# A change to a kernel

A Trainium2 kernel in raw Bass. Each change is traced through the code before it is run; then its result is given, and at the end why.

## The inputs

From the reference program:

~~~python
D_MODEL = 1024
BATCH = 1
SEQ = 256
DEPTH = 2
CHUNK = 64
POOL_WIDTH = D_MODEL // 4
POOL_WINDOWS = (2, 4, 8, 16)
POOL_GROUPS = len(POOL_WINDOWS)
POOL_GROUP_DIM = POOL_WIDTH // POOL_GROUPS
CONV_WIDTH = D_MODEL // 4
CONV_KERNEL = 31
ATTN_HEADS = 8
HEAD_DIM = 64
ATTN_WIDTH = ATTN_HEADS * HEAD_DIM
N_BRANCH = 3
Q_BLOCK = 128
D_FF = 2816
N_EXPERTS = 8
TOP_K = 2
D_FF_EXPERT = 3584
EPS = 1e-6
N_DENSE = (DEPTH + 1) // 2
N_MOE = DEPTH // 2
OFF_POOL = 0
OFF_CONV = OFF_POOL + POOL_WIDTH
OFF_Q = OFF_CONV + 2 * CONV_WIDTH
OFF_K = OFF_Q + ATTN_WIDTH
OFF_V = OFF_K + ATTN_WIDTH
OFF_F = OFF_V + ATTN_WIDTH
OFF_G = OFF_F + ATTN_HEADS
IN_COLS = OFF_G + N_BRANCH * D_MODEL
kernel_name = "hybrid_pool_conv_fox_moe_trunk"
_drawn_inputs = setup_inputs
def setup_inputs(seed: int = 0) -> dict:
    key = jax.random.key(seed)
    ks = jax.random.split(key, 32)
    L, D = DEPTH, D_MODEL
    nrm = lambda k, shape, fan_in: jax.random.normal(k, shape, jnp.float32) * (fan_in ** -0.5)
    gain = lambda k, shape: 1.0 + 0.05 * jax.random.normal(k, shape, jnp.float32)
    small = lambda k, shape: 0.02 * jax.random.normal(k, shape, jnp.float32)
    return {
        "x": jax.random.normal(ks[0], (BATCH, SEQ, D), jnp.float32),
        "g_mix": gain(ks[1], (L, D)),
        "w_in": nrm(ks[2], (L, D, IN_COLS), D),
        "b_gate": small(ks[3], (L, N_BRANCH * D)),
        "b_forget": jax.random.uniform(ks[4], (L, ATTN_HEADS), jnp.float32, 1.0, 6.0),
        "pool_w": nrm(ks[5], (L, POOL_GROUPS, POOL_GROUP_DIM, POOL_GROUP_DIM), POOL_GROUP_DIM),
        "pool_scale": gain(ks[6], (L, POOL_WIDTH)),
        "conv_w": nrm(ks[7], (L, CONV_KERNEL, CONV_WIDTH), CONV_KERNEL),
        "conv_b": small(ks[8], (L, CONV_WIDTH)),
        "conv_ln_g": gain(ks[9], (L, CONV_WIDTH)),
        "conv_ln_b": small(ks[10], (L, CONV_WIDTH)),
        "q_norm_g": gain(ks[11], (L, HEAD_DIM)),
        "k_norm_g": gain(ks[12], (L, HEAD_DIM)),
        "w_br_pool": nrm(ks[13], (L, POOL_WIDTH, D), POOL_WIDTH),
        "w_br_conv": nrm(ks[14], (L, CONV_WIDTH, D), CONV_WIDTH),
        "w_br_attn": nrm(ks[15], (L, ATTN_WIDTH, D), ATTN_WIDTH),
        "w_out": nrm(ks[16], (L, D, D), D),
        "g_ffn": gain(ks[17], (L, D)),
        "ffn_w1": nrm(ks[18], (N_DENSE, D, D_FF), D),
        "ffn_w3": nrm(ks[19], (N_DENSE, D, D_FF), D),
        "ffn_w2": nrm(ks[20], (N_DENSE, D_FF, D), D_FF),
        "router_w": nrm(ks[21], (N_MOE, D, N_EXPERTS), D),
        "exp_w1": nrm(ks[22], (N_MOE, N_EXPERTS, D, D_FF_EXPERT), D),
        "exp_w3": nrm(ks[23], (N_MOE, N_EXPERTS, D, D_FF_EXPERT), D),
        "exp_w2": nrm(ks[24], (N_MOE, N_EXPERTS, D_FF_EXPERT, D), D_FF_EXPERT),
    }
def setup_inputs(seed=0):
    import zlib
    import numpy as np
    out = dict(_drawn_inputs(seed))
    spreads = {}
    factors = {'b_gate': 2.678, 'conv_ln_b': 2.748, 'k_norm_g': 3.007}
    for name, (base, spread) in spreads.items():
        noise = np.random.default_rng([zlib.crc32(name.encode()), seed]).standard_normal(out[name].shape)
        drawn = base * np.exp(spread * noise) if base else spread * noise
        out[name] = __import__('jax').numpy.asarray(drawn.astype(out[name].dtype))
    for name, factor in factors.items():
        out[name] = (out[name] * factor).astype(out[name].dtype)
    return out
~~~

## The kernel

This version passes the check below. Parts that the changes do not touch are left out, as marked.

~~~python
from contextlib import ExitStack
import numpy as np
import concourse.bass as bass
from concourse import mybir
F32 = mybir.dt.float32
F32R = mybir.dt.float32r
I32 = mybir.dt.int32
U32 = mybir.dt.uint32
ALU = mybir.AluOpType
ACT = mybir.ActivationFunctionType
AX_X = mybir.AxisListType.X
P = 128
D = 1024
KC = D // P
S = 256
TT = S // P
# ... lines 17 to 27 left out
EXTRA_JOBS = 3
# ... lines 29 to 79 left out
def trunk(nc, xt, consts, params, w_in, w_br_pool, w_br_conv, w_br_attn, w_out,
          ffn_w1, ffn_w3, ffn_w2, exp_w1, exp_w3, exp_w2, out):
    with ExitStack() as ctx:
# ... lines 83 to 167 left out
        tmp8 = sb("tmp8", [P, TT, 8])
        cnt = sb("cnt", [P, 6, 8])
        over = sb("over", [P, EXTRA_JOBS, 8])
        jobs = sb("jobs", [P, 3, TT, 12])
# ... lines 172 to 232 left out
        def _(sp):
# ... lines 234 to 291 left out
            njobs = sp.value_load(jobi[0:1, 12:13], min_val=EXPERTS, max_val=EXPERTS + EXTRA_JOBS)
# ... lines 293 to 300 left out
        def _(pool):
            for l in range(DEPTH):
# ... lines 303 to 306 left out
                for m in range(4):
                    pool.wait_ge(s["unit_used_dve"], len(DVE_UNITS) * l + DVE_UNITS.index(25 + m) + 1)
                    dst = hf[:, 2 * m:2 * m + 2, :]
                    nc.gpsimd.tensor_tensor(dst, dst, gate[:, 8 + 2 * m:8 + 2 * m + 2, :],
                                            ALU.add).then_inc(s["two_merged"], 1)
# ... lines 312 to 318 left out
        def _(act):
# ... lines 320 to 508 left out
            def experts():
# ... lines 510 to 586 left out
                njobs = act.value_load(jobi[0:1, 12:13], min_val=EXPERTS, max_val=EXPERTS + EXTRA_JOBS)
# ... lines 588 to 612 left out
        def _(dve):
            steps = [0]
            def step(ins):
                ins.then_inc(s["dve_step"], 1)
                steps[0] += 1
            def stepped():
                dve.wait_ge(s["dve_step"], steps[0])
# ... lines 620 to 622 left out
            def norm(nn):
# ... lines 624 to 631 left out
                for k in range(KC):
                    if nn == 0 and k == 4:
                        small_low(0)
                    nc.vector.scalar_tensor_tensor(
                        out=hf[:, k, :], in0=xT[:, k, :], scalar=A(nn // 2, (A_GMIX, A_GFFN)[nn % 2] + k),
                        in1=rinv[:, 0:S], op0=ALU.mult, op1=ALU.mult).then_inc(s["norm_h"], 1)
# ... lines 638 to 640 left out
            def x_scaled_low(nn, m):
                dve.wait_ge(s["xg_high"], 4 * nn + m + 1)
                for k in (2 * m, 2 * m + 1):
                    ins = nc.vector.scalar_tensor_tensor(
                        out=yL[:, k, :], in0=xT[:, k, :], scalar=A(nn // 2, (A_GMIX, A_GFFN)[nn % 2] + k),
                        in1=yH[:, k, :].bitcast(F32), op0=ALU.mult, op1=ALU.subtract)
                ins.then_inc(s["xg_low"], 1)
            def mixer(l):
# ... lines 649 to 652 left out
                step(nc.vector.memset(zp[:, :, 0:PAD], 0.0))
# ... lines 654 to 657 left out
                def run_taps(n):
                    for c, k in taps[tapped[0]:tapped[0] + n]:
                        tapped[0] += 1
                        w = A(l, A_CONVW + c * TAPS + k)
                        if k == 0:
                            step(nc.vector.tensor_scalar(cv[:, c, :], zp[:, c, 0:S], w, A(l, A_CONVB + c), ALU.mult, ALU.add))
                            continue
                        dve.wait_ge(s["dve_step"], steps[0] - (k < TAPS - 1))
                        ins = nc.vector.scalar_tensor_tensor(out=cv[:, c, :], in0=zp[:, c, k:k + S], scalar=w,
                                                             in1=cv[:, c, :], op0=ALU.mult, op1=ALU.add)
                        if k < TAPS - 1:
                            step(ins)
                        else:
                            ins.then_inc(s["ln_taps"], 1)
                def head_max(h):
                    dve.wait_ge(s["scores"], 8 * l + h + 1)
                    for t, (a, z) in enumerate(((0, 128), (128, 384))):
                        nc.vector.tensor_reduce(negmax[:, h % 2, t:t + 1], bank[4 + h % 2][:, a:z], AX_X, ALU.max,
                                                negate=True).then_inc(s["max_done"], 1)
                def head_norm(h):
                    dve.wait_ge(s["exp_done"], 2 * (8 * l + h) + 2)
                    step(nc.vector.reciprocal(pinv[:, h % 2, :], psum_[:, h % 2, :]))
                    stepped()
                    for t, (a, z) in enumerate(((0, 128), (128, 384))):
                        nc.vector.tensor_scalar(prob[:, h % 2, a:z], prob[:, h % 2, a:z], pinv[:, h % 2, t:t + 1],
                                                None, ALU.mult).then_inc(s["prob_done"], 1)
                def branch(u):
# ... lines 685 to 689 left out
                    ins = nc.vector.scalar_tensor_tensor(out=to, in0=g, scalar=1.0, in1=fold(bank[UNIT_BANK[u]][:], 2),
                                                         op0=ALU.add, op1=ALU.mult)
                    ins.then_inc(s["unit_used_dve"], 1)
                    if br == 2:
                        dve.wait_ge(s["unit_used_dve"], len(DVE_UNITS) * l + DVE_UNITS.index(u) + 1)
                        dve.wait_ge(s["two_merged"], 4 * l + m + 1)
                        nc.vector.tensor_tensor(dst, dst, g, ALU.add).then_inc(s["merged"], 1)
                def residual(u):
                    m = u - 33
                    unit_ready(dve, l, u)
                    if m == 0:
                        step(nc.vector.tensor_tensor(xT[:, 1, :], xT[:, 1, :], bank[4][:, S:2 * S], ALU.add))
                        stepped()
                        nc.vector.tensor_tensor(xT[:, 0, :], xT[:, 0, :], bank[UNIT_BANK[u]][:, 0:S],
                                                ALU.add).then_inc(s["unit_used_dve"], 1)
                        return
                    nc.vector.tensor_tensor(xT[:, 2 * m:2 * m + 2, :], xT[:, 2 * m:2 * m + 2, :],
                                            fold(bank[UNIT_BANK[u]][:], 2), ALU.add).then_inc(s["unit_used_dve"], 1)
                def merged_low(m):
                    dve.wait_ge(s["merged_high"], 4 * l + m + 1)
                    nc.vector.scalar_tensor_tensor(
                        out=hL[:, 2 * m:2 * m + 2, :], in0=hf[:, 2 * m:2 * m + 2, :], scalar=0.5,
                        in1=hH[:, 2 * m:2 * m + 2, :].bitcast(F32), op0=ALU.mult,
# ... lines 713 to 717 left out
                for n in range(3, MIX_PIECES):
# ... lines 719 to 721 left out
                    if n == 14:
                        dve.wait_ge(s["pool_lin"], l + 1)
                        for c in range(2):
                            ins = nc.vector.tensor_scalar(yf[:, c, :], bank[3][:, c * S:c * S + S], A(l, A_PSCALE + c),
                                                          None, ALU.mult)
# ... lines 727 to 735 left out
                    if n == 20:
                        dve.wait_ge(s["ln_mean"], l + 1)
                        for c in range(CONVC):
                            nc.vector.scalar_tensor_tensor(out=cv[:, c, :], in0=bank[3][:, 0:S], scalar=-1.0 / 256,
                                                           in1=cv[:, c, :], op0=ALU.mult, op1=ALU.add).then_inc(s["ln_zc"], 1)
                    if n == 22:
                        dve.wait_ge(s["ln_root"], l + 1)
                        step(nc.vector.reciprocal(rinv[:, 0:S], rt[:, 0:S]))
                        stepped()
                        for c in range(CONVC):
                            step(nc.vector.scalar_tensor_tensor(out=cv[:, c, :], in0=cv[:, c, :], scalar=A(l, A_LNG + c),
                                                                in1=rinv[:, 0:S], op0=ALU.mult, op1=ALU.mult))
                        stepped()
                        for c in range(CONVC):
                            nc.vector.tensor_scalar(cv[:, c, :], cv[:, c, :], A(l, A_LNB + c), None,
                                                    ALU.add).then_inc(s["ln_v"], 1)
                    if n == 23:
                        y_low_attn(2)
                        dve.wait_ge(s["ln_th"], l + 1)
                        step(nc.vector.scalar_tensor_tensor(out=cs[:], in0=cs[:], scalar=1.0, in1=cv[:],
                                                            op0=ALU.add, op1=ALU.mult))
                        stepped()
                        nc.vector.tensor_scalar(yf[:], cs[:], 0.5, None, ALU.mult).then_inc(s["y_full"], 1)
# ... lines 759 to 779 left out
                    if n == 5:
                        dve.wait_ge(s["f_logits"], l + 1)
                        step(nc.vector.tensor_tensor(
                            fg[:, 0, :].rearrange("p (t h) -> p t h", t=TT), bank[3][:, 256:272].rearrange("p (t h) -> p t h", t=TT),
                            A(l, A_BF, 8).unsqueeze(1).to_broadcast([P, TT, HEADS]), ALU.add))
                        stepped()
                        nc.vector.scalar_tensor_tensor(out=fg[:, 1, :], in0=fg[:, 0, :], scalar=-1.0, in1=fg[:, 0, :],
                                                       op0=ALU.mult, op1=ALU.max).then_inc(s["f_soft"], 1)
                        nc.vector.tensor_scalar(fg[:, 4, :], fg[:, 0, :], 0.0, None, ALU.min).then_inc(s["f_soft"], 1)
                    split_low(dve, b + n)
                    if n == 6:
                        dve.wait_ge(s["unit_used_act"], len(ACT_UNITS) * l + ACT_UNITS.index(3) + 1)
                        step(nc.vector.tensor_scalar(cs[:], cs[:], 0.5, 0.5, ALU.mult, ALU.add))
                        stepped()
                        nc.vector.tensor_tensor(zp[:, :, PAD:], cs[:], fold(bank[UNIT_BANK[2]][:], 2),
                                                ALU.mult).then_inc(s["unit_used_dve"], 1)
                        dve.wait_ge(s["unit_used_dve"], len(DVE_UNITS) * l + 1)
                    if 8 <= n <= 11:
                        u = n - 4
                        dve.wait_ge(s["qk_root"], 4 * l + u - P_Q + 1)
                        step(nc.vector.reciprocal(rinv[:], rt[:]))
                        stepped()
                        nc.vector.scalar_tensor_tensor(
                            out=qk[:, 2 * (u - P_Q):2 * (u - P_Q) + 2, :], in0=fold(bank[UNIT_BANK[u]][:], 2),
                            scalar=A(l, A_QG if u < P_K else A_KG), in1=fold(rinv[:], 2),
                            op0=ALU.mult, op1=ALU.mult).then_inc(s["unit_used_dve"], 1)
                    if n == 9:
# ... lines 807 to 812 left out
                        nc.vector.tensor_tensor(sel8[:], ident[:, 0:8], ident[:, 32:40],
                                                ALU.add).then_inc(s["head_rows"], 1)
# ... lines 815 to 829 left out
            def dense():
                norm(1)
                def block_steps(par_, before, last=False, first=False):
                    if last:
                        dve.wait_ge(s["d_low"], before)
                    if first:
                        both = rinv[:, 0:S].unsqueeze(1).to_broadcast([P, 2, S])
                        dve.wait_ge(s["used"], DENSE0 + 2)
                        for m, b in enumerate((0, 2)):
                            at = slice(m * S, m * S + S)
                            nc.vector.tensor_tensor(sl[:, at], bank[b][:, at], rinv[:, 0:S], ALU.mult).then_inc(s["d_scaled"], 1)
                        split_low(dve, DENSE0 + 3)
                        dve.wait_ge(s["d_silu"], 1)
                        step(nc.vector.tensor_tensor(fold(gu[:], 2), fold(gu[:], 2), both, ALU.mult))
                        stepped()
                        step(nc.vector.tensor_tensor(gu[:, 0:S], gu[:, 0:S], bank[0][:, S:2 * S], ALU.mult))
                        stepped()
                        nc.vector.tensor_tensor(gu[:, S:2 * S], gu[:, S:2 * S], bank[2][:, 0:S], ALU.mult).then_inc(s["d_mult"], 1)
                    else:
                        dve.wait_ge(s["d_silu"], before + 1)
                        nc.vector.tensor_tensor(gu[:], sl[:], bank[2 + par_][:], ALU.mult).then_inc(s["d_mult"], 1)
# ... lines 851 to 856 left out
                        if not (first and u == 0):
                            split_low(dve, c, i)
                            split_low(dve, c + 1, i)
                        block_steps(u, i * 2 + u, first=first and u == 0)
                        split_low(dve, c + 2, i)
                pair(0, first=True)
                with dve.Fori(1, (DENSE_BLOCKS - 1) // 2) as i:
                    pair(i)
                split_low(dve, DENSE0 + DENSE_PIECES - 1)
                block_steps(0, DENSE_BLOCKS - 1, last=True)
                split_low(dve, BASE[1])
                for m in range(4):
                    if m < 3:
                        dve.wait_ge(s["d_y"], m + 1)
                    else:
                        dve.wait_ge(s["used"], BASE[1])
                    nc.vector.tensor_tensor(xT[:, 2 * m:2 * m + 2, :], xT[:, 2 * m:2 * m + 2, :], fold(bank[4 + m][:], 2),
                                            ALU.add).then_inc(s["d_res"], 1)
                    if m:
                        x_scaled_low(2, m - 1)
                x_scaled_low(2, 3)
                split_low(dve, BASE[1] + 1)
                split_low(dve, BASE[1] + 2)
                dve.wait_ge(s["d_res"], 4)
            def ht_low(f):
                t, half_ = GROUPS[f]
                cols = slice(512 * half_, 512 * half_ + 512)
                dve.wait_ge(s["ht_high"], f + 1)
                nc.vector.scalar_tensor_tensor(out=htL[:, t, cols], in0=bank[XG_BANKS[f]][:], scalar=rtok[:, t:t + 1],
                                               in1=htH[:, t, cols].bitcast(F32), op0=ALU.mult,
                                               op1=ALU.subtract).then_inc(s["ht_low"], 1)
            def route():
                iota8 = C(C_IOTA)[:, 0:8]
                step(nc.vector.memset(jobs[:], 0.0))
                step(nc.vector.memset(jobf[:], 0.0))
                dve.wait_ge(s["f_raw"], 3)
                nc.vector.tensor_copy(f8, bank[7][0:8, S:2 * S]).then_inc(s["f_copied"], 1)
                dve.wait_ge(s["norm_root"], 4)
                nc.vector.reciprocal(rtok, root2).then_inc(s["norm_step"], 1)
                dve.wait_ge(s["norm_step"], 4)
                dve.wait_ge(s["r_logits"], 1)
                for t in range(TT):
                    step(nc.vector.tensor_scalar(lg[:, t, :], bank[7][:, 8 * t:8 * t + 8], rtok[:, t:t + 1], None, ALU.mult))
                stepped()
                for t in range(TT):
                    step(nc.vector.max(top[:, t, :], lg[:, t, :]))
                stepped()
                for t in range(TT):
                    step(nc.vector.max_index(topi[:, t, :], top[:, t, :], lg[:, t, :]))
                nc.vector.tensor_tensor(wt[:, 0, :], top[:, :, 1], top[:, :, 0], ALU.subtract).then_inc(s["r_lg"], 1)
                stepped()
                step(nc.vector.tensor_copy(topf[:], topi[:]))
                stepped()
                for t in range(TT):
                    for a in range(2):
                        step(nc.vector.tensor_scalar(pick[:, a, t, :], iota8, topf[:, t, a:a + 1], None, ALU.is_equal))
                stepped()
                sel = jobs[:, 0, :, 0:8]
                nc.vector.tensor_tensor(sel, pick[:, 0], pick[:, 1], ALU.add).then_inc(s["r_pick"], 1)
                ht_low(0)
                ht_low(1)
                dve.wait_ge(s["r_rank"], 1)
                nc.vector.tensor_copy(jobs[:, 1, :, 0:8], bank[7][:, 32:48].rearrange("p (t e) -> p t e", t=TT)).then_inc(s["tables"], 1)
                step(nc.vector.tensor_copy(cnt[:, 0, :], bank[7][:, 64:72]))
                dve.wait_ge(s["tables"], 1)
                make_perm(0, perm, 0)
                ht_low(2)
                ht_low(3)
            def job_weights():
                dve.wait_ge(s["r_exp"], 1)
                step(nc.vector.tensor_scalar(wt[:, 2, :], wt[:, 1, :], 1.0, None, ALU.add))
                stepped()
                step(nc.vector.reciprocal(wt[:, 3, :], wt[:, 2, :]))
                stepped()
                step(nc.vector.tensor_tensor(wt[:, 2, :], wt[:, 1, :], wt[:, 3, :], ALU.mult))
                stepped()
                for t in range(TT):
                    step(nc.vector.tensor_scalar(tmp8[:, t, :], pick[:, 1, t, :], wt[:, 2, t:t + 1], None, ALU.mult))
                stepped()
                for t in range(TT):
# ... lines 937 to 943 stand in the diff
                stepped()
                step(nc.vector.tensor_tensor(cnt[:, 2, :], cnt[:, 1, :], cnt[:, 4, :], ALU.mult))
                stepped()
                step(nc.vector.max(cnt[:, 3, :], cnt[:, 2, :]))
                step(nc.vector.tensor_reduce(cnt[:, 5, 0:1], cnt[:, 1, :], AX_X, ALU.add))
                stepped()
                for k in range(EXTRA_JOBS):
# ... lines 951 to 963 stand in the diff
                step(nc.vector.tensor_scalar(jobf[:, 12:13], cnt[:, 5, 0:1], float(EXPERTS), None, ALU.add))
                stepped()
                step(nc.vector.tensor_scalar(jobf[:, 8:8 + EXTRA_JOBS], jobf[:, 8:8 + EXTRA_JOBS], float(EXPERTS - 1), None, ALU.min))
                stepped()
                nc.vector.tensor_copy(jobi[:], jobf[:]).then_inc(s["jobs_ready"], 1)
            def make_perm(q, dst, j):
                for t in range(TT):
                    nc.vector.tensor_scalar(dst[:, t, :], C(C_IOTA), jobs[:, 1, t, bass.ds(j, 1)], jobs[:, q, t, bass.ds(j, 1)],
                                            ALU.is_equal, ALU.mult).then_inc(s["m_perm"], 1)
            def add_rows(count, q):
                dve.wait_ge(s["m_comb"], count + q + 1)
                dst = xacc[:, q // 2, 512 * (q % 2):512 * (q % 2) + 512]
# ... lines 976 to 981 stand in the diff
                    nc.vector.tensor_tensor(guE[:, 512 * a:512 * a + 512], slE[:, 512 * a:512 * a + 512], bank[(1, 6)[a]][:],
                                            ALU.mult).then_inc(s["m_mult"], 1)
                def t_low(count, a):
                    dve.wait_ge(s["m_high"], count)
                    ge = slice(512 * a, 512 * a + 512)
                    nc.vector.tensor_tensor(geL[:, ge], bank[TURN_BANKS[a]][:], geH[:, ge].bitcast(F32),
                                            ALU.subtract).then_inc(s["m_low"], 1)
                def y_low(j):
                    for h in range(2):
                        dve.wait_ge(s["m_yhigh"], j * 2 + (h + 1))
                        nc.vector.scalar_tensor_tensor(
                            out=ysL[:, 512 * h:512 * h + 512], in0=bank[2 + h][:], scalar=gslot[:],
                            in1=ysH[:, 512 * h:512 * h + 512].bitcast(F32), op0=ALU.mult,
                            op1=ALU.subtract).then_inc(s["m_ylow"], 1)
                def job(j):
                    r0, c = j * EXP_BLOCKS, MOE0
                    for k in range(3 if isinstance(j, int) else 0, 4):
                        split_low(dve, c + k, r0)
                    if not isinstance(j, int):
                        y_low(j)
                    c += 4
                    split_low(dve, c, r0)
                    mult(r0 + 1, j * JOB_PIECES + (MOE0 + 4), 0)
                    if isinstance(j, int):
                        dve.wait_ge(s["x_copied"], 4)
                    add_rows(j * 4, 0)
                    split_low(dve, c + 1, r0)
                    for i in range(WIDE):
                        for k in range(0 if i else 2, 6):
                            split_low(dve, c + k, r0)
                            if i == 0 and k == 2:
                                add_rows(j * 4, 1)
                            elif i == 0 and k == 4:
                                add_rows(j * 4, 2)
                            elif i == 1 and k == 1:
                                add_rows(j * 4, 3)
                        for a in range(2 if i else 1):
                            t_low(r0 + (2 * i + a if i else 1), a)
                        for k in range(6, 10):
                            split_low(dve, c + k, r0)
                        for a in range(2):
                            mult(r0 + (2 * i + 2 + a), j * JOB_PIECES + (c + 8), a)
                        if i:
                            split_low(dve, c + 10, r0)
                        if isinstance(j, int) and i == 0:
                            job_weights()
                        if i == 1:
                            make_perm(0, perm, j + 1)
                            make_perm(0, permC, j)
                            nc.vector.tensor_copy(gcol[:].unsqueeze(2), jobs[:, 2, :, bass.ds(j, 1)]).then_inc(s["m_gate"], 1)
# ... lines 1032 to 1039 stand in the diff
                    for a in range(2):
                        t_low(r0 + 2 * WIDE + a, a)
                    split_low(dve, c + 2, r0)
                    split_low(dve, c + 3, r0)
                job(0)
                dve.wait_ge(s["jobs_ready"], 1)
                njobs = dve.value_load(jobi[0:1, 12:13], min_val=EXPERTS, max_val=EXPERTS + EXTRA_JOBS)
                with dve.Fori(1, njobs) as j:
                    job(j)
                y_low(njobs)
                for q in range(4):
                    add_rows(njobs * 4, q)
            nc.vector.memset(warm, 1.0).then_inc(s["ones_set"], 1)
            nc.vector.memset(ones[:], 1.0).then_inc(s["ones_set"], 1)
            nc.vector.memset(wh[5][:, 0:512].bitcast(F32), 0.0).then_inc(s["ones_set"], 1)
            dve.wait_ge(s["gains_in"], 16)
            for m in range(4):
                if m == 2:
                    dve.wait_ge(s["first_high"], 1)
                    nc.vector.tensor_tensor(wl[0][:, 0:PIECE // 2], raw[0][:, 0:PIECE // 2], wh[0][:, 0:PIECE // 2].bitcast(F32),
                                            ALU.subtract).then_inc(s["first_low"], 1)
                dve.wait_ge(x_in[m], 16)
                x_scaled_low(0, m)
            dve.wait_ge(s["high_done"], 1)
            nc.vector.tensor_tensor(wl[0][:, PIECE // 2:], raw[0][:, PIECE // 2:], wh[0][:, PIECE // 2:].bitcast(F32),
                                    ALU.subtract).then_inc(s["split_done"], 1)
            split_low(dve, 1)
            split_low(dve, 2)
            for l in range(DEPTH):
                if l:
                    small_low(l)
                mixer(l)
                dense() if l == 0 else experts()
        @block.tensor
        def _(pe):
            def keep_awake(count, b, lhs, rhs):
                for i in range(count):
                    pe.matmul(bank[b][:], lhs, rhs, start=True, stop=True)
            def norm_stats(nn, m):
                pe.wait_ge(s["squares"], 4 * nn + m + 1)
                for k in (2 * m, 2 * m + 1):
                    ins = pe.matmul(bank[3][:, 0:S], ones[:], hf[:, k, :], start=k == 0, stop=k == KC - 1)
                if m == 3:
                    ins.then_inc(s["norm_stats"], 1)
            def small_h(dst, at, nn):
                terms = []
                for k in range(KC):
                    if k % 2 == 0:
                        pe.wait_ge(s["h_low_done"], 4 * nn + k // 2 + 1)
                    terms = [(wfH[:, at + 8 * k:at + 8 * k + P], wfL[:, at + 8 * k:at + 8 * k + P], hH[:, k, :], hL[:, k, :])]
                    ins = products(pe, dst, terms, start=k == 0, stop=k == KC - 1)
                ins.then_inc(s["f_raw"], 1)
            def small_turn(b, at, count, name):
                pe.wait_ge(s["f_copied"], count)
                for t in range(TT):
                    ins = pe.transpose(bank[b][:, at + 8 * t:at + 8 * t + 8], f8[:, t * P:t * P + P], C(C_IDENT)[0:8, 0:8])
                ins.then_inc(s[name], 1)
            def bank_free(l, u):
                v = UNIT_BEFORE[u]
                if v is not None:
                    who, name = (ACT_UNITS, "unit_used_act") if v in ACT_UNITS else (DVE_UNITS, "unit_used_dve")
                    pe.wait_ge(s[name], len(who) * l + who.index(v) + 1)
            def channel_unit(l, u, H, L, act_h, act_l, columns, between=None):
                bank_free(l, u)
                K = H.shape[1]
                for m in range(2):
                    if m and between:
                        between()
                    c0 = columns + m * P
                    for k in range(K):
                        ins = products(pe, bank[UNIT_BANK[u]][:, m * S:m * S + S], [
                            (H[:, k, c0:c0 + P], L[:, k, c0:c0 + P], act_h[:, k, :], act_l[:, k, :])],
                            start=k == 0, stop=k == K - 1)
                ins.then_inc(s["used" if UNIT_LAST[u] else "unit_part"], 1)
            def logits(k):
                if k % 2 == 0:
                    pe.wait_ge(s["xg_low"], 12 + k // 2 + 1)
                at = 64 + 8 * k
                return products(pe, bank[7][:, S:2 * S], [
                    (wfH[:, at:at + P], wfL[:, at:at + P], yH[:, k, :], yL[:, k, :])], start=k == 0, stop=k == KC - 1)
# ... lines 1120 to 1139 left out
            def mixer(l):
# ... lines 1141 to 1201 left out
                def head_scores(h):
# ... lines 1203 to 1214 left out
                    pe.matmul(B[:, 0:384], sel8[:, h:h + 1].to_broadcast([P, P]), crow[:], start=True, stop=False)
# ... lines 1216 to 1357 left out
            def experts():
# ... lines 1359 to 1373 left out
                sel = [jobs[:, 0, t, 0:8] for t in range(TT)]
# ... lines 1375 to 1482 left out
                njobs = pe.value_load(jobi[0:1, 12:13], min_val=EXPERTS, max_val=EXPERTS + EXTRA_JOBS)
# ... lines 1484 to 1549 left out
~~~

## The check

Each version is built for the chip and then run in the instruction-level simulator with its race detector on. The run must end, and the outputs must be finite and agree with the reference within bounds. A version can fail by a data race, a semaphore race, a deadlock, NaN or inf, wrong values, a read of memory that it has not written, or a refusal by the build. The simulator fills memory that was never written with NaN and refuses most reads of bytes that still belong to an earlier tile.

## Change 1, to the kernel above

~~~diff
--- before.py
+++ after.py
@@ -937,7 +937,14 @@
                     step(nc.vector.scalar_tensor_tensor(out=jobs[:, 2, t, 0:8], in0=pick[:, 0, t, :], scalar=wt[:, 3, t:t + 1],
                                                         in1=tmp8[:, t, :], op0=ALU.mult, op1=ALU.add))
                 stepped()
-            def job_extras():
+            def extra_columns(q):
+                for k in range(EXTRA_JOBS):
+                    step(nc.vector.tensor_tensor(tmp8[:], jobs[:, q, :, 0:8],
+                                                 over[:, k, :].unsqueeze(1).to_broadcast([P, TT, 8]), ALU.mult))
+                    stepped()
+                    step(nc.vector.tensor_reduce(jobs[:, q, :, 8 + k:9 + k], tmp8[:], AX_X, ALU.add))
+                    stepped()
+            def job_counts():
                 iota8 = C(C_IOTA)[:, 0:8]
                 step(nc.vector.tensor_scalar(cnt[:, 1, :], cnt[:, 0, :], P + 0.5, None, ALU.is_gt))
                 step(nc.vector.tensor_scalar(cnt[:, 4, :], iota8, -1.0, 16.0, ALU.mult, ALU.add))
@@ -951,13 +958,8 @@
                     step(nc.vector.scalar_tensor_tensor(out=over[:, k, :], in0=cnt[:, 2, :], scalar=cnt[:, 3, k:k + 1],
                                                         in1=cnt[:, 1, :], op0=ALU.is_equal, op1=ALU.mult))
                 stepped()
-                for k in range(EXTRA_JOBS):
-                    for q in range(3):
-                        step(nc.vector.tensor_tensor(tmp8[:], jobs[:, q, :, 0:8],
-                                                     over[:, k, :].unsqueeze(1).to_broadcast([P, TT, 8]), ALU.mult))
-                        stepped()
-                        step(nc.vector.tensor_reduce(jobs[:, q, :, 8 + k:9 + k], tmp8[:], AX_X, ALU.add))
-                        stepped()
+                for q in range(2):
+                    extra_columns(q)
                 step(nc.vector.tensor_scalar(jobs[:, 1, :, 8:8 + EXTRA_JOBS], jobs[:, 1, :, 8:8 + EXTRA_JOBS], -float(P), None, ALU.add))
                 step(nc.vector.tensor_copy(jobf[:, 0:8], iota8))
                 step(nc.vector.tensor_scalar(jobf[:, 8:8 + EXTRA_JOBS], cnt[:, 3, 0:EXTRA_JOBS], -1.0, 16.0, ALU.mult, ALU.add))
@@ -976,6 +978,8 @@
                 nc.vector.tensor_tensor(dst, dst, bank[COMBINE_BANKS[q]][:], ALU.add).then_inc(s["m_add"], 1)
             def experts():
                 route()
+                job_counts()
+                stepped()
                 def mult(count, up_done, a):
                     dve.wait_ge(s["used"], up_done)
                     dve.wait_ge(s["m_silu"], count)
@@ -1032,8 +1036,7 @@
                         if i:
                             split_low(dve, c + 11, r0)
                         if isinstance(j, int) and i == 1:
-                            job_extras()
-                            stepped()
+                            extra_columns(2)
                         c += 12 if i else 10
                     split_low(dve, c, r0)
                     split_low(dve, c + 1, r0)
~~~

### Trace

1. Hunks in order.
   - Hunk 1 adds `extra_columns(q)`, which reads `jobs[:, q, :, 0:8]` and `over`, and writes `tmp8` and `jobs[:, q, :, 8:11]`. It also renames `job_extras` to `job_counts`.
   - Hunk 2 replaces the k/q loop over three q by `extra_columns` for q = 0 and 1. The -128 offset, `jobf` and `jobi` work stays after it.
   - Hunk 3 calls `job_counts()` and `stepped()` right after `route()`.
   - Hunk 4 replaces `job_extras()` and its `stepped()` in job 0, i == 1, by `extra_columns(2)`.
   - Buffers: `cnt`, `over`, `tmp8`, `jobs`, `jobf`, `jobi`. Semaphores: `dve_step`, `jobs_ready`. No shape or allocation changes.

2. `extra_columns` alone. For k = 0, the product goes to `tmp8` as a step, then `stepped()`. The reduce goes to `jobs[:, q, :, 8:9]`, then `stepped()`. For k = 1 and 2 the `tmp8` rewrite follows a wait on the previous reduce. The last trip, k = 2, writes column 10 and waits. Operands are [128, 2, 8] in SBUF with `over` broadcast, the same instructions as before. `over` is written for k = 0..2 and followed by `stepped()`. The helper closes internally.

3. Is the q = 2 table complete when `extra_columns(2)` runs? In job 0, the i == 0 trip ends with `job_weights()`, which fills `jobs[:, 2, t, 0:8]` and ends in `stepped()`. The call stands in the i == 1 trip. `over` was produced long before, under waited steps. The preceding gate copy for j = 0 reads column 0, while the new writes go to 8..10. Columns 8..10 of q = 2 are first needed in the `Fori` loop at j >= 8, after the last `stepped()` of the helper. This part is ordered.

4. Are q = 0 and q = 1 ready at the new early call? `jobs[:, 0, :, 0:8]` is written with `.then_inc(s["r_pick"], 1)`. It feeds the PE operand `sel`, and DVE waits on `r_rank` afterwards. The deciding PE lines are left out, but later `stepped()` calls inside `job_counts`, before q = 0 is read, cover younger DVE instructions on the strict FIFO engine. `jobs[:, 1, :, 0:8]` increments `tables`, and `dve.wait_ge(s["tables"], 1)` precedes `make_perm`. Both sources have waits before use. The new writes to columns 8..10 are disjoint from PE's `sel` columns 0..7 and from `make_perm(0, perm, 0)`, which reads column 0. The initial memset of `jobs` was a step, waited on several times in `route()`.

5. `jobs_ready` now rises before job 0. It still rises once, on the copy to `jobi`, after `stepped()` on the clamped `jobf`. DVE waits for it after `job(0)`, and a threshold of 1 is met earlier and stays met. `jobf` columns 0..10 and 12 are written before the clamp and the copy, and its memset in `route()` was waited on. Nothing in `job_counts()` waits for another engine, so no wait cycle arises on the printed lines. The extra latency alone is harmless.

6. The `dve_step` count. Formerly 3 × 3 × 2 = 18 column steps ran in one place. Now 2 × 3 × 2 = 12 run early and 6 run in job 0. All of them run in static Python code outside `Fori`: the guard is `isinstance(j, int) and i == 1`. Thresholds follow `steps[0]` in issue order, so no threshold is skipped or unreachable.

7. The first operand of `job_counts()` needs its own trace. `route()` ends:
   - `jobs[:, 1, :, 0:8]` copy, incrementing `tables`;
   - `step(nc.vector.tensor_copy(cnt[:, 0, :], bank[7][:, 64:72]))`, step number N;
   - `dve.wait_ge(s["tables"], 1)`;
   - `make_perm(0, perm, 0)`, two instructions incrementing `m_perm`;
   - `ht_low(2)` and `ht_low(3)`, waiting for `ht_high` 3 and 4.
   
   The next instruction is `step(nc.vector.tensor_scalar(cnt[:, 1, :], cnt[:, 0, :], P + 0.5, None, ALU.is_gt))`. It reads the 8 fp32 values per partition that step N wrote. Which wait requires `dve_step` >= N before it?

8. Candidates for that wait. `tables` is incremented by the copy issued before step N, so reaching 1 does not show that step N finished. `make_perm` waits for nothing and reads only `jobs` and a constant. `ht_low` waits for ACT's `ht_high`. The ACT lines are left out, but the visible data it concerns are `XG_BANKS`, `htH` and `rtok`, none of which needs `cnt`. The trailing `stepped()` of `job_counts()` and its internal one, before `cnt[:, 2, :]`, both come after the read. No printed line orders the pair.

9. Was it ordered before? Formerly `job_extras()` ran at i == 1 of job 0, after `job_weights()`. That function issues `stepped()` repeatedly, with thresholds beyond N, so the `cnt[:, 0, :]` copy was known complete. Moving the call ahead of `job_weights()` drops those waits. The added `stepped()` stands after the call instead of before it.

10. Do the four intervening DVE instructions serve as the order? The Trainium skill, on VectorE perf modes, says the DRAIN does not make a same-engine read-after-write safe. It lists a semaphore or one intervening DVE op as removing the measured staleness on silicon. So silicon values would probably be right here, but that is an observation about timing, not a semaphore order that a race detector can follow. The kernel itself waits even across an intervening instruction: `run_taps` uses `dve.wait_ge(s["dve_step"], steps[0] - (k < TAPS - 1))`, covering the write before the latest one. The pair in step 7 has no such wait.

11. Weighing. Columns, counts, `jobs_ready` timing and the gate table are coherent, so wrong values or a hang are not expected. The remaining fault is the read of `cnt[:, 0, :]` right after `route()` with no wait on step N. It is present on every schedule unless an unseen ACT wait for `ht_high` reaches past `m_perm` or `dve_step`. The forecast is that the race detector reports an unordered write and read of `cnt` on the Vector engine.

Verdict before the run: it fails with a data race (chance of passing: 12 in 100).

### Result

The version failed with a data race.

~~~text
RaceCondition: Single-core race (core 0)
READ(cnt) without proper synchronization with prior op WRITE(cnt) which is DVE instruction #551, but this READ is only synchronized with DVE instructions through #550.
Prior Instruction I-2694 : DVE TensorCopy out=[dt.float32@cnt_set:[[48, 128], [1, 8]]] in=[dt.float32@bank7_set+64:[[512, 128], [1, 8]]]  update:S[dve_step]++1
Current Instruction I-2702 : DVE TensorScalarPtr out=[dt.float32@cnt_set+8:[[48, 128], [1, 8]]] in=[dt.float32@cnt_set:[[48, 128], [1, 8]], 128.5] op0=AluOpType.is_gt reverse0=False op1=AluOpType.bypass reverse1=False apply_transpose=False is_tensor_scalar_addr=False is_scalar_tensor_tensor=False is_tensor_tensor_scan=False negate_second_output=False  update:S[dve_step]++1
~~~

## Trying a fix

Step 7 of the trace found it. I-2694 is step N, the copy from `bank[7][:, 64:72]`, DVE #551. I-2702 is the `is_gt` read; its coverage through #550 is the `tables` copy before step N. A `stepped()` before `job_counts()` supplies the missing wait.

~~~diff
--- before.py
+++ after.py
@@ -979,4 +979,5 @@
             def experts():
                 route()
+                stepped()
                 job_counts()
                 stepped()
~~~

The new wait covers step N, whose increment stands earlier in the DVE queue, so it cannot deadlock and no count moves. The remaining reads of `cnt`, `over`, `tmp8` and `jobf` follow waited steps, and `sel` lies before #550. The risk left is a left-out line of another engine that relied on `jobs_ready` or the extra columns coming late, which the first fault would have hidden. That risk looks small. Chance of passing: 91 in 100.

The patched version passed the check.

The pass confirms that the one missing order was the wait on step N. It does not show how a chip behaves, on which the patched version was not run. The patch cures the fault: at that point `steps[0]` is N, so the wait is no wider than needed, and it keeps the whole change. A `stepped()` in `route()` directly after the `cnt` copy would also do.

## Why change 1 failed

The deciding rule is the race check's: on the Vector engine, a same-engine read needs a wait or an explicit drain that covers the write. The Trainium skill on VectorE perf modes agrees that the DRAIN after every DVE op does not supply it. Before the change, the `stepped()` calls of `job_weights()` protected the read. With four DVE ops between, a chip would likely read the right counts, but the skill's measurement is on other instruction pairs.

The trace in hindsight. The forecast was right, and steps 7 and 8 decided it.

Recounted and correct: four intervening instructions, and 18 steps split into 12 and 6.

Steps 4, 8 and 11 leaned on left-out PE or ACT lines. The result settles the doubt about `ht_high`, since it did not order the pair. The patched version's pass raises no objection to the early `jobs` reads, the `jobs_ready` timing or the late `extra_columns(2)`.

To carry over. When a block is moved earlier on the Vector engine, list the waits it used to inherit and check, for each input, that a wait before the first read of that input covers its last write. A wait on another semaphore, raised by an instruction issued before that write, does not cover it.
